# A change to a kernel

A Trainium2 kernel in Tile. Each change is traced through the code before it is run; then its result is given, and at the end why.

## The reference

~~~python
import numpy as np
def setup_inputs():
    B, N = 8, 2176
    return {
        "a": np.random.randn(B, N, N).astype(np.float32),
        "b": np.random.randn(B, N, N).astype(np.float32),
    }
def reference(a, b):
    prod = np.matmul(a, b)
    traces = np.diagonal(prod, axis1=1, axis2=2).sum(axis=-1)
    return traces.astype(np.float32)
import numpy as _np_drawn
_drawn = setup_inputs
def setup_inputs():
    _np_drawn.random.seed(228853995)
    return _drawn()
~~~

## The kernel

This version passes the check below.

~~~python
from contextlib import ExitStack
import concourse.bass as bass
import concourse.tile as tile
from concourse import mybir
from concourse._compat import with_exitstack
class Counted:
    def __init__(self, nc, name):
        self.sem, self.count = nc.alloc_semaphore(name), 0
    def by(self, ins, n=1):
        ins.then_inc(self.sem, n)
        self.count += n
        return self.count
@with_exitstack
def kernel_body(
    ctx: ExitStack,
    tc: tile.TileContext,
    a: bass.AP,
    b: bass.AP,
    out: bass.AP,
):
    nc = tc.nc
    P = 128
    BATCH, N, N2 = a.shape
    assert N == N2 and N % P == 0
    NT = N // P
    SIX, FIVE = 6, 5
    TWICE = 2 * SIX
    assert TWICE + FIVE == NT
    LAST = BATCH - 1
    bf16 = mybir.dt.bfloat16
    f32 = mybir.dt.float32
    MUL, ADD = mybir.AluOpType.mult, mybir.AluOpType.add
    SLOTS = 3
    HALF = 8 * P
    const = ctx.enter_context(tc.tile_pool(name="const", bufs=1))
    big = ctx.enter_context(tc.tile_pool(name="big", bufs=1))
    psum = ctx.enter_context(tc.tile_pool(name="psum", bufs=1, space=bass.MemoryType.PSUM))
    at = big.tile([P, NT, N], bf16, tag="at")
    a_six = big.tile([P, TWICE, N], bf16, tag="a_six")
    b_six = big.tile([P, TWICE, N], bf16, tag="b_six")
    five = big.tile([P, FIVE, N], bf16, tag="five")
    identity32 = const.tile([P, P], f32, tag="identity32")
    identity16 = const.tile([P, P], bf16, tag="identity16")
    ones = const.tile([P, 1], f32, tag="ones")
    sums = const.tile([P, 2 * LAST], f32, tag="sums")
    late = const.tile([P, 16], f32, tag="late")
    diagonal = const.tile([P, P], bf16, tag="diagonal")
    result = const.tile([P, BATCH], f32, tag="result")
    slots = [psum.tile([P, 8, P], f32, tag=f"aT{k}", name=f"aT{k}") for k in range(SLOTS)]
    trace_ps = psum.tile([P, P], f32, tag="trace")
    total = psum.tile([1, 2 * LAST + 16], f32, tag="total")
    groups = [(0, SIX), (SIX * P, SIX), (TWICE * P, FIVE)]
    def tiles_of(rows, start, m):
        words = rows.bitcast(f32)
        dst = at[:, :, start:start + P * m].rearrange("q v (p r) -> q v p r", r=m)
        pairs, singles = [], []
        for first, bm in groups:
            v = first // P
            if bm % 2 == 0:
                for t in range(bm // 2):
                    pairs.append((v + 2 * t, first // 2 + t, bm // 2))
            else:
                singles += [(v + r, first + r, bm) for r in range(bm)]
        for v, c0, step in pairs:
            yield (
                [(f32, r, words[:, r, c0:c0 + step * (P - 1) + 1:step]) for r in range(m)],
                dst[:, v:v + 2, :, :],
                lambda ps: ps[:, 0:m, :].bitcast(bf16).rearrange("q r (p s) -> q s p r", s=2),
            )
        each = 16 // m
        for at0 in range(0, len(singles), each):
            some = singles[at0:at0 + each]
            yield (
                [
                    (bf16, n * m + r, rows[:, r, c0:c0 + step * (P - 1) + 1:step])
                    for n, (_, c0, step) in enumerate(some) for r in range(m)
                ],
                dst[:, some[0][0]:some[0][0] + len(some), :, :],
                lambda ps, k=len(some): ps.bitcast(bf16).rearrange("q a b -> q (a b)")[
                    :, 0:k * m * P
                ].rearrange("q (n r p) -> q n p r", r=m, p=P),
            )
    six_tiles = [
        t for g in range(2)
        for t in tiles_of(a_six[:, g * SIX:(g + 1) * SIX, :], g * SIX * P, SIX)
    ]
    five_tiles = list(tiles_of(five, TWICE * P, FIVE))
    tiles = five_tiles + six_tiles
    EACH, HEAD = len(tiles), len(five_tiles)
    SECOND = HEAD + len(six_tiles) // 2
    on_vector = [n for n in range(EACH) if n % 4 == 2]
    on_scalar = [n for n in range(EACH) if n % 4 != 2]
    def flat(t):
        return t.rearrange("p r k -> p (r k)")
    def six(src):
        return src[0:TWICE * P, :].rearrange("(g p r) k -> p g (r k)", g=2, r=SIX)
    def rows_of(src, start, m, r0, r1):
        return src[start:start + P * m, :].rearrange("(p r) k -> p (r k)", r=m)[:, r0 * N:r1 * N]
    by_twos = "p (g r) k -> p g (r k)"
    def last_b(v):
        if v < TWICE:
            return b_six[:, v, :]
        return five[:, v - TWICE, :]
    class Piece:
        def __init__(self, v0, v1, lo=0, hi=N, parts=((0, P),)):
            self.v0, self.v1, self.lo, self.hi, self.parts = v0, v1, lo, hi, parts
            t, base = (b_six, 0) if v0 < TWICE else (five, TWICE)
            start, m = next((s, m) for s, m in groups if s <= v0 * P < s + m * P)
            r0, r1 = v0 - start // P, v1 - start // P
            assert r1 <= m and (v1 - v0 == 1 or (lo, hi) == (0, N))
            self.dst = flat(t[:, v0 - base:v1 - base, :])[:, lo:hi + (v1 - v0 - 1) * N]
            src = b[LAST, start:start + P * m, :].rearrange("(p r) k -> p (r k)", r=m)
            self.src = src[:, r0 * N + lo:(r1 - 1) * N + hi]
    pieces = [
        Piece(0, 3), Piece(3, 6), Piece(6, 9), Piece(9, 12), Piece(12, 14),
        Piece(14, 15), Piece(15, 16),
        Piece(16, 17, 4 * P, N), Piece(16, 17, P, 4 * P), Piece(16, 17, 0, P),
    ]
    shares = [
        (0, 3, 0, N), (3, 6, 0, N), (6, 9, 0, N), (9, 12, 0, N), (12, 13, 0, N), (14, 15, 0, N),
        (15, 16, HALF, N), (16, 17, 4 * P, 8 * P),
    ]
    with tc.tile_critical(no_gpsimd_drain=True) as section:
        def counted(name):
            return Counted(nc, name)
        d_a6, d_a5, d_b6, d_b5 = (counted(f"load_{x}") for x in ("a6", "a5", "b6", "b5"))
        d_half = [counted(f"half{g}") for g in range(2)]
        d_late = [counted(f"late{n}") for n in range(len(pieces))]
        zeros, ready = counted("zeros"), counted("ready")
        moved, made = nc.alloc_semaphore("moved"), nc.alloc_semaphore("made")
        free = [nc.alloc_semaphore(f"free{k}") for k in range(SLOTS)]
        scalar_done, vector_done = counted("scalar_done"), counted("vector_done")
        product, early, added = counted("product"), counted("early"), counted("added")
        parts, summed, resulted = counted("parts"), counted("summed"), counted("resulted")
        stored, idle = counted("stored"), nc.alloc_semaphore("idle")
        act, dve = nc.scalar, nc.vector
        words, middle = flat(b_six[:, 0:2, :].bitcast(f32)), N // 2
        row_in, row_cast = counted("row_in"), counted("row_cast")
        row_in.by(act.dma_start(out=words, in_=rows_of(a[0], TWICE * P, FIVE, 0, 1)), 16)
        act.wait_ge(row_in.sem, 16)
        row_cast.by(act.copy(out=five[:, 0, :middle], in_=words[:, :middle]))
        ready.by(dve.memset(ones, 1.0))
        for t in (identity32, identity16):
            zeros.by(dve.memset(t, 0.0))
        dve.wait_ge(row_in.sem, 16)
        row_cast.by(dve.tensor_copy(out=five[:, 0, middle:], in_=words[:, middle:]))
        gp = nc.gpsimd
        arrivals = []
        def fetch(count, dst, src, opens=0):
            reached = count.by(gp.dma_start(out=dst, in_=src), 16)
            if opens:
                arrivals.append((count.sem, reached, opens))
        for n in range(BATCH):
            if n == 0:
                fetch(d_a5, flat(five[:, 1:FIVE, :]), rows_of(a[0], TWICE * P, FIVE, 1, FIVE), 1)
            else:
                gp.wait_ge(product.sem, 2 * n - 1)
                fetch(d_a5, flat(five), rows_of(a[n], TWICE * P, FIVE, 0, FIVE), 1)
                gp.wait_ge(made, EACH * n)
            if n < LAST:
                fetch(d_a6, a_six.rearrange(by_twos, g=2), six(a[n]), 2)
            else:
                for g in range(2):
                    fetch(
                        d_half[g], flat(a_six[:, g * SIX:(g + 1) * SIX, :]),
                        rows_of(a[n], g * SIX * P, SIX, 0, SIX), 1,
                    )
            if n == 0:
                tc.wait_critical_data_deps()
                gp.wait_ge(zeros.sem, 2)
                for t in (identity32, identity16):
                    ready.by(gp.affine_select(
                        out=t, in_=t, compare_op=mybir.AluOpType.not_equal, fill=1.0, base=0,
                        pattern=[[-1, P]], channel_multiplier=1,
                    ))
            if n < LAST:
                gp.wait_ge(made, EACH * n + HEAD)
                fetch(d_b5, flat(five), rows_of(b[n], TWICE * P, FIVE, 0, FIVE))
                if n:
                    gp.wait_ge(product.sem, 2 * n)
                dst, src = b_six.rearrange(by_twos, g=2), six(b[n])
                fetch(d_b6, dst, src)
                continue
            gp.wait_ge(product.sem, 2 * n)
            for k, piece in enumerate(pieces):
                if piece.v0 == TWICE:
                    gp.wait_ge(made, EACH * n + HEAD)
                for p0, p1 in piece.parts:
                    fetch(d_late[k], piece.dst[p0:p1], piece.src[p0:p1])
        for _ in range(20):
            gp.sem_inc(idle)
        gp.drain()
        sp = nc.sync
        sp.wait_ge(row_cast.sem, 2)
        for sem, reached, opens in arrivals:
            sp.wait_ge(sem, reached)
            sp.sem_inc(moved, opens)
        pe = nc.tensor
        pe.addr_align(bass.FETCH_BLOCK_INSTRUCTIONS, offset=0, max_nops=0)
        pe.wait_ge(ready.sem, 3)
        for k in range(SLOTS):
            pe.sem_inc(free[k])
        with nc.Fori(0, BATCH, engines=(mybir.EngineType.PE,), hint_back_edge=True):
            for n, (moves, _, _) in enumerate(tiles):
                if n in (0, HEAD, SECOND):
                    pe.wait_ge(moved, 1).then_inc(moved, -1)
                ps = slots[n % SLOTS]
                pe.wait_ge(free[n % SLOTS], n // SLOTS + 1)
                for dtype, place, src in moves:
                    if dtype == f32:
                        last = pe.transpose(ps[:, place, :], src, identity32)
                    else:
                        ps16 = ps.bitcast(bf16).rearrange("q a b -> q (a b)")
                        last = pe.transpose(ps16[:, place * P:(place + 1) * P], src, identity16)
                last.then_inc(made, 1)
            for k in range(SLOTS):
                uses = len(range(k, EACH, SLOTS))
                pe.wait_ge(free[k], uses).then_inc(free[k], -uses)
        pe.wait_ge(product.sem, 2 * LAST)
        early.by(pe.matmul(total[:, 0:2 * LAST], ones, sums, start=True, stop=True))
        pe.wait_ge(scalar_done.sem, BATCH)
        pe.wait_ge(vector_done.sem, BATCH)
        work = []
        for k, piece in enumerate(pieces):
            for v in range(piece.v0, piece.v1):
                row = last_b(v)
                for c in range(piece.lo, piece.hi, P):
                    if not any(v0 <= v < v1 and lo <= c < hi for v0, v1, lo, hi in shares):
                        work.append((k, at[:, v, c:c + P], row[:, c:c + P]))
        waited = -1
        for w, (k, x, y) in enumerate(work):
            if k != waited:
                pe.wait_ge(d_late[k].sem, d_late[k].count)
                waited = k
            ins = pe.matmul(trace_ps, x, y, start=w == 0, stop=w == len(work) - 1)
        added.by(ins)
        for n in range(BATCH):
            for t in on_scalar:
                _, dst, view = tiles[t]
                if t == on_scalar[0] and n:
                    act.wait_ge(product.sem, 2 * n)
                act.wait_ge(made, EACH * n + t + 1)
                ins = act.copy(out=dst, in_=view(slots[t % SLOTS]))
                if t != on_scalar[-1]:
                    ins.then_inc(free[t % SLOTS], 1)
                else:
                    scalar_done.by(ins)
        def multiply_reduce(x, y, acc, out=None):
            return dve.tensor_tensor_reduce(
                out=x if out is None else out, in0=x, in1=y, scale=1.0, scalar=0.0,
                op0=MUL, op1=ADD, accum_out=acc,
            )
        for n in range(BATCH):
            for t in on_vector:
                _, dst, view = tiles[t]
                if t == on_vector[0] and n:
                    dve.wait_ge(product.sem, 2 * n)
                dve.wait_ge(made, EACH * n + t + 1)
                ins = dve.tensor_copy(out=dst, in_=view(slots[t % SLOTS]))
                if t != on_vector[-1]:
                    ins.then_inc(free[t % SLOTS], 1)
                else:
                    vector_done.by(ins)
            dve.wait_ge(vector_done.sem, n + 1).then_inc(free[on_vector[-1] % SLOTS], 1)
            if n == LAST:
                continue
            dve.wait_ge(scalar_done.sem, n + 1).then_inc(free[on_scalar[-1] % SLOTS], 1)
            for k, (load, full, t, v0) in enumerate((
                (d_b5, 16 * (n + 1), five, TWICE), (d_b6, 16 * (n + 1), b_six, 0),
            )):
                dve.wait_ge(load.sem, full)
                product.by(multiply_reduce(
                    flat(at[:, v0:v0 + t.shape[1], :]), flat(t), sums[:, 2 * n + k:2 * n + k + 1],
                ))
        dve.wait_ge(early.sem, 1)
        dve.reduce_sum(
            out=result[:1, 0:LAST],
            in_=total[:, 0:2 * LAST].rearrange("o (b n) -> o b n", n=2),
            axis=mybir.AxisListType.X,
        )
        copied = {2: EACH * LAST + SECOND + 8, 4: None}
        for cols, (v0, v1, lo, hi) in enumerate(shares):
            k = next(k for k, p in enumerate(pieces) if p.v0 <= v0 < p.v1 and p.lo <= lo < p.hi)
            assert v1 <= pieces[k].v1 and hi <= pieces[k].hi
            if copied.get(cols):
                dve.wait_ge(made, copied[cols])
            elif cols in copied:
                dve.wait_ge(scalar_done.sem, BATCH)
            dve.wait_ge(d_late[k].sem, d_late[k].count)
            if v1 - v0 > 1:
                x, y = flat(at[:, v0:v1, :]), flat(b_six[:, v0:v1, :])
            else:
                x, y = at[:, v0, lo:hi], last_b(v0)[:, lo:hi]
            parts.by(multiply_reduce(x, y, late[:, cols:cols + 1]))
        cols = len(shares)
        dve.wait_ge(added.sem, 1)
        parts.by(multiply_reduce(identity32, trace_ps, late[:, cols:cols + 1], out=diagonal))
        cols += 1
        pe.wait_ge(parts.sem, cols)
        summed.by(pe.matmul(
            total[:, 2 * LAST:2 * LAST + cols], ones, late[:, :cols], start=True, stop=True,
        ))
        dve.wait_ge(summed.sem, 1)
        resulted.by(dve.reduce_sum(
            out=result[:1, LAST:], in_=total[:, 2 * LAST:2 * LAST + cols],
            axis=mybir.AxisListType.X,
        ))
        act.wait_ge(resulted.sem, 1)
        stored.by(act.dma_start(
            out=out.rearrange("(a b) -> a b", a=1), in_=result[:1, :],
        ), 16)
    landed = gp.to_reg(16)
    awaited = gp.wait_ge(stored.sem, landed).then_inc(stored.sem, 1)
    tc.add_manual_dep(
        awaited.ins, section.name,
        mybir.DependencyInfo(mybir.DependencyClass.NoSync, mybir.DependencyReason.DATA),
    )
_INS = ['a', 'b']
_OUTS = [((8,), 'float32')]
def kernel(**inputs):
    import numpy as _np
    import concourse.bacc as _bacc
    import concourse.tile as _tile
    from concourse import mybir as _mybir
    from concourse.bass_utils import run_bass_kernel_spmd as _run
    nc = _bacc.Bacc("TRN2", target_bir_lowering=False, num_devices=1)
    arrays, args = {}, []
    for name in _INS:
        a = _np.ascontiguousarray(inputs[name])
        if a.dtype.kind in "iu":
            a = a.astype(_np.int64)
        arrays[f"in_{name}_dram"] = a
        args.append(nc.dram_tensor(f"in_{name}_dram", a.shape, _mybir.dt.from_np(a.dtype), kind="ExternalInput").ap())
    for i, (shape, dtype) in enumerate(_OUTS):
        dt = _mybir.dt.from_np(_np.dtype(dtype))
        args.append(nc.dram_tensor(f"out_{i}_dram", shape, dt, kind="ExternalOutput").ap())
    with _tile.TileContext(nc) as tc:
        kernel_body(tc, *args)
    r = _run(nc, [arrays], core_ids=[0])
    got = tuple(r.results[0][f"out_{i}_dram"] for i in range(len(_OUTS)))
    return got[0]
~~~

## The check

Each version is built for the chip and then run in the instruction-level simulator with its race detector on. The run must end, and the outputs must be finite and agree with the reference within bounds. A version can fail by a data race, a semaphore race, a deadlock, NaN or inf, wrong values, a read of memory that it has not written, or a refusal by the build. The simulator fills memory that was never written with NaN and refuses most reads of bytes that still belong to an earlier tile. Tile gives a tile its slot at its first write; tiles of one tag take their slots in the order in which the code first writes them, while other ready work may be reordered; a deadlock over slots is found when the kernel is built.

## Change 1, to the kernel above

~~~diff
--- before.py
+++ after.py
@@ -27,28 +27,31 @@
     TWICE = 2 * SIX
     assert TWICE + FIVE == NT
     LAST = BATCH - 1
+    A_FIVE, A_SIXES = 0, (FIVE * P, FIVE * P + SIX * P)
+    CUT = A_SIXES[1]
     bf16 = mybir.dt.bfloat16
     f32 = mybir.dt.float32
     MUL, ADD = mybir.AluOpType.mult, mybir.AluOpType.add
-    SLOTS = 3
+    SLOTS, PRODUCTS = 3, 3
     HALF = 8 * P
     const = ctx.enter_context(tc.tile_pool(name="const", bufs=1))
     big = ctx.enter_context(tc.tile_pool(name="big", bufs=1))
     psum = ctx.enter_context(tc.tile_pool(name="psum", bufs=1, space=bass.MemoryType.PSUM))
     at = big.tile([P, NT, N], bf16, tag="at")
-    a_six = big.tile([P, TWICE, N], bf16, tag="a_six")
+    a_six = big.tile([P, SIX, N], bf16, tag="a_six")
+    a_five = big.tile([P, FIVE, N], bf16, tag="a_five")
     b_six = big.tile([P, TWICE, N], bf16, tag="b_six")
-    five = big.tile([P, FIVE, N], bf16, tag="five")
+    b_five = big.tile([P, FIVE, N], bf16, tag="b_five")
     identity32 = const.tile([P, P], f32, tag="identity32")
     identity16 = const.tile([P, P], bf16, tag="identity16")
     ones = const.tile([P, 1], f32, tag="ones")
-    sums = const.tile([P, 2 * LAST], f32, tag="sums")
+    sums = const.tile([P, PRODUCTS * LAST], f32, tag="sums")
     late = const.tile([P, 16], f32, tag="late")
     diagonal = const.tile([P, P], bf16, tag="diagonal")
     result = const.tile([P, BATCH], f32, tag="result")
     slots = [psum.tile([P, 8, P], f32, tag=f"aT{k}", name=f"aT{k}") for k in range(SLOTS)]
     trace_ps = psum.tile([P, P], f32, tag="trace")
-    total = psum.tile([1, 2 * LAST + 16], f32, tag="total")
+    total = psum.tile([1, PRODUCTS * LAST + 16], f32, tag="total")
     groups = [(0, SIX), (SIX * P, SIX), (TWICE * P, FIVE)]
     def tiles_of(rows, start, m):
         words = rows.bitcast(f32)
@@ -80,16 +83,14 @@
                     :, 0:k * m * P
                 ].rearrange("q (n r p) -> q n p r", r=m, p=P),
             )
-    six_tiles = [
-        t for g in range(2)
-        for t in tiles_of(a_six[:, g * SIX:(g + 1) * SIX, :], g * SIX * P, SIX)
-    ]
-    five_tiles = list(tiles_of(five, TWICE * P, FIVE))
-    tiles = five_tiles + six_tiles
+    five_tiles = list(tiles_of(a_five, A_FIVE, FIVE))
+    six_tiles = [list(tiles_of(a_six, start, SIX)) for start in A_SIXES]
+    tiles = five_tiles + six_tiles[0] + six_tiles[1]
     EACH, HEAD = len(tiles), len(five_tiles)
-    SECOND = HEAD + len(six_tiles) // 2
-    on_vector = [n for n in range(EACH) if n % 4 == 2]
-    on_scalar = [n for n in range(EACH) if n % 4 != 2]
+    SECOND = HEAD + len(six_tiles[0])
+    assert len(six_tiles[0]) % SLOTS == 0
+    on_vector = [n for n in range(EACH) if n % 4 == 3]
+    on_scalar = [n for n in range(EACH) if n % 4 != 3]
     def flat(t):
         return t.rearrange("p r k -> p (r k)")
     def six(src):
@@ -100,11 +101,11 @@
     def last_b(v):
         if v < TWICE:
             return b_six[:, v, :]
-        return five[:, v - TWICE, :]
+        return b_five[:, v - TWICE, :]
     class Piece:
         def __init__(self, v0, v1, lo=0, hi=N, parts=((0, P),)):
             self.v0, self.v1, self.lo, self.hi, self.parts = v0, v1, lo, hi, parts
-            t, base = (b_six, 0) if v0 < TWICE else (five, TWICE)
+            t, base = (b_six, 0) if v0 < TWICE else (b_five, TWICE)
             start, m = next((s, m) for s, m in groups if s <= v0 * P < s + m * P)
             r0, r1 = v0 - start // P, v1 - start // P
             assert r1 <= m and (v1 - v0 == 1 or (lo, hi) == (0, N))
@@ -112,19 +113,26 @@
             src = b[LAST, start:start + P * m, :].rearrange("(p r) k -> p (r k)", r=m)
             self.src = src[:, r0 * N + lo:(r1 - 1) * N + hi]
     pieces = [
-        Piece(0, 3), Piece(3, 6), Piece(6, 9), Piece(9, 12), Piece(12, 14),
+        Piece(0, 3), Piece(3, 5), Piece(5, 6), Piece(6, 9), Piece(9, 12), Piece(12, 14),
         Piece(14, 15), Piece(15, 16),
         Piece(16, 17, 4 * P, N), Piece(16, 17, P, 4 * P), Piece(16, 17, 0, P),
     ]
+    BEFORE, LEAVE = 2, 8
     shares = [
-        (0, 3, 0, N), (3, 6, 0, N), (6, 9, 0, N), (9, 12, 0, N), (12, 13, 0, N), (14, 15, 0, N),
-        (15, 16, HALF, N), (16, 17, 4 * P, 8 * P),
+        (0, 0, 3, 0, CUT), (1, 3, 5, 0, CUT), (2, 5, 6, 0, CUT), (2, 0, 6, CUT, N),
+        (3, 6, 9, 0, N), (4, 9, 11, 0, N), (6, 14, 15, 0, N), (7, 15, 16, HALF, N),
+        (8, 16, 17, 4 * P, 8 * P),
     ]
+    def on_vector_engine(v, c):
+        return any(v0 <= v < v1 and lo <= c < hi for _, v0, v1, lo, hi in shares)
+    words, middle = flat(b_six[:, 0:2, :].bitcast(f32)), N // 2
+    nc.scalar.dma_start(out=words, in_=rows_of(a[0], A_FIVE, FIVE, 0, 1))
+    nc.scalar.copy(out=a_five[:, 0, :middle], in_=words[:, :middle])
+    nc.vector.tensor_copy(out=a_five[:, 0, middle:], in_=words[:, middle:])
     with tc.tile_critical(no_gpsimd_drain=True) as section:
         def counted(name):
             return Counted(nc, name)
         d_a6, d_a5, d_b6, d_b5 = (counted(f"load_{x}") for x in ("a6", "a5", "b6", "b5"))
-        d_half = [counted(f"half{g}") for g in range(2)]
         d_late = [counted(f"late{n}") for n in range(len(pieces))]
         zeros, ready = counted("zeros"), counted("ready")
         moved, made = nc.alloc_semaphore("moved"), nc.alloc_semaphore("made")
@@ -133,38 +141,39 @@
         product, early, added = counted("product"), counted("early"), counted("added")
         parts, summed, resulted = counted("parts"), counted("summed"), counted("resulted")
         stored, idle = counted("stored"), nc.alloc_semaphore("idle")
-        act, dve = nc.scalar, nc.vector
-        words, middle = flat(b_six[:, 0:2, :].bitcast(f32)), N // 2
-        row_in, row_cast = counted("row_in"), counted("row_cast")
-        row_in.by(act.dma_start(out=words, in_=rows_of(a[0], TWICE * P, FIVE, 0, 1)), 16)
-        act.wait_ge(row_in.sem, 16)
-        row_cast.by(act.copy(out=five[:, 0, :middle], in_=words[:, :middle]))
-        ready.by(dve.memset(ones, 1.0))
-        for t in (identity32, identity16):
-            zeros.by(dve.memset(t, 0.0))
-        dve.wait_ge(row_in.sem, 16)
-        row_cast.by(dve.tensor_copy(out=five[:, 0, middle:], in_=words[:, middle:]))
+        class Stay:
+            def __init__(self, which):
+                self.which, self.eng = which, nc.engines[which]
+                self.regs = nc.alloc_registers(f"stay_{which.name}", engines=(which,))
+                nc.regs_mov(self.regs, 0)
+                self.head = f"stay_{which.name}_head"
+                self.eng.br(self.head)
+                nc.switch_bb(self.head)
+            def mark(self):
+                self.at = self.eng.mark_branch_hint_location()
+            def end(self):
+                after = f"stay_{self.which.name}_after"
+                self.eng.br_lt(self.regs, 0, on_true=self.head, on_false=after).branch_hint(self.at)
+                nc.switch_bb(after)
         gp = nc.gpsimd
+        gp_stays = Stay(mybir.EngineType.Pool)
+        gp_stays.mark()
         arrivals = []
-        def fetch(count, dst, src, opens=0):
+        def fetch(count, dst, src, opens=False):
             reached = count.by(gp.dma_start(out=dst, in_=src), 16)
             if opens:
-                arrivals.append((count.sem, reached, opens))
+                arrivals.append((count.sem, reached))
+        def fetch_six(n, g):
+            fetch(d_a6, flat(a_six), rows_of(a[n], A_SIXES[g], SIX, 0, SIX), True)
+        def fetch_pieces(some):
+            for k in some:
+                fetch(d_late[k], pieces[k].dst, pieces[k].src)
         for n in range(BATCH):
-            if n == 0:
-                fetch(d_a5, flat(five[:, 1:FIVE, :]), rows_of(a[0], TWICE * P, FIVE, 1, FIVE), 1)
-            else:
-                gp.wait_ge(product.sem, 2 * n - 1)
-                fetch(d_a5, flat(five), rows_of(a[n], TWICE * P, FIVE, 0, FIVE), 1)
+            r0 = 0 if n else 1
+            fetch(d_a5, flat(a_five[:, r0:, :]), rows_of(a[n], A_FIVE, FIVE, r0, FIVE), True)
+            if n:
                 gp.wait_ge(made, EACH * n)
-            if n < LAST:
-                fetch(d_a6, a_six.rearrange(by_twos, g=2), six(a[n]), 2)
-            else:
-                for g in range(2):
-                    fetch(
-                        d_half[g], flat(a_six[:, g * SIX:(g + 1) * SIX, :]),
-                        rows_of(a[n], g * SIX * P, SIX, 0, SIX), 1,
-                    )
+            fetch_six(n, 0)
             if n == 0:
                 tc.wait_critical_data_deps()
                 gp.wait_ge(zeros.sem, 2)
@@ -173,51 +182,72 @@
                         out=t, in_=t, compare_op=mybir.AluOpType.not_equal, fill=1.0, base=0,
                         pattern=[[-1, P]], channel_multiplier=1,
                     ))
+            else:
+                gp.wait_ge(product.sem, PRODUCTS * n - 1)
             if n < LAST:
-                gp.wait_ge(made, EACH * n + HEAD)
-                fetch(d_b5, flat(five), rows_of(b[n], TWICE * P, FIVE, 0, FIVE))
-                if n:
-                    gp.wait_ge(product.sem, 2 * n)
-                dst, src = b_six.rearrange(by_twos, g=2), six(b[n])
-                fetch(d_b6, dst, src)
-                continue
-            gp.wait_ge(product.sem, 2 * n)
-            for k, piece in enumerate(pieces):
-                if piece.v0 == TWICE:
-                    gp.wait_ge(made, EACH * n + HEAD)
-                for p0, p1 in piece.parts:
-                    fetch(d_late[k], piece.dst[p0:p1], piece.src[p0:p1])
+                fetch(d_b6, b_six.rearrange(by_twos, g=2), six(b[n]))
+            else:
+                fetch_pieces(range(BEFORE))
+            gp.wait_ge(made, EACH * n + SECOND)
+            fetch_six(n, 1)
+            if n:
+                gp.wait_ge(product.sem, PRODUCTS * n)
+            if n < LAST:
+                fetch(d_b5, flat(b_five), rows_of(b[n], TWICE * P, FIVE, 0, FIVE))
+            else:
+                fetch_pieces(range(BEFORE, len(pieces)))
         for _ in range(20):
             gp.sem_inc(idle)
         gp.drain()
         sp = nc.sync
-        sp.wait_ge(row_cast.sem, 2)
-        for sem, reached, opens in arrivals:
+        for sem, reached in arrivals:
             sp.wait_ge(sem, reached)
-            sp.sem_inc(moved, opens)
+            sp.sem_inc(moved, 1)
         pe = nc.tensor
-        pe.addr_align(bass.FETCH_BLOCK_INSTRUCTIONS, offset=0, max_nops=0)
+        class Loop:
+            def __init__(self, name, turns):
+                self.name, self.turns = name, turns
+                self.regs = nc.alloc_registers(name, engines=(mybir.EngineType.PE,))
+                nc.regs_mov(self.regs, 0)
+                pe.br(f"{name}_head")
+                nc.switch_bb(f"{name}_head")
+            def mark(self):
+                self.at = pe.mark_branch_hint_location()
+            def end(self):
+                nc.regs_alu(self.regs, self.regs, 1, op=ADD)
+                pe.br_lt(
+                    self.regs, self.turns, on_true=f"{self.name}_head", on_false=f"{self.name}_end",
+                ).branch_hint(self.at)
+                nc.switch_bb(f"{self.name}_end")
+        def transposes(some, base):
+            pe.wait_ge(moved, 1).then_inc(moved, -1)
+            uses = [0] * SLOTS
+            for n, (moves, _, _) in enumerate(some):
+                k = (base + n) % SLOTS
+                uses[k] += 1
+                pe.wait_ge(free[k], uses[k])
+                for dtype, place, src in moves:
+                    if dtype == f32:
+                        last = pe.transpose(slots[k][:, place, :], src, identity32)
+                    else:
+                        ps16 = slots[k].bitcast(bf16).rearrange("q a b -> q (a b)")
+                        last = pe.transpose(ps16[:, place * P:(place + 1) * P], src, identity16)
+                last.then_inc(made, 1)
+            for k in range(SLOTS):
+                pe.sem_inc(free[k], -uses[k])
         pe.wait_ge(ready.sem, 3)
         for k in range(SLOTS):
             pe.sem_inc(free[k])
-        with nc.Fori(0, BATCH, engines=(mybir.EngineType.PE,), hint_back_edge=True):
-            for n, (moves, _, _) in enumerate(tiles):
-                if n in (0, HEAD, SECOND):
-                    pe.wait_ge(moved, 1).then_inc(moved, -1)
-                ps = slots[n % SLOTS]
-                pe.wait_ge(free[n % SLOTS], n // SLOTS + 1)
-                for dtype, place, src in moves:
-                    if dtype == f32:
-                        last = pe.transpose(ps[:, place, :], src, identity32)
-                    else:
-                        ps16 = ps.bitcast(bf16).rearrange("q a b -> q (a b)")
-                        last = pe.transpose(ps16[:, place * P:(place + 1) * P], src, identity16)
-                last.then_inc(made, 1)
-            for k in range(SLOTS):
-                uses = len(range(k, EACH, SLOTS))
-                pe.wait_ge(free[k], uses).then_inc(free[k], -uses)
-        pe.wait_ge(product.sem, 2 * LAST)
-        early.by(pe.matmul(total[:, 0:2 * LAST], ones, sums, start=True, stop=True))
+        batches = Loop("batches", BATCH)
+        transposes(five_tiles, 0)
+        halves = Loop("halves", 2)
+        halves.mark()
+        transposes(six_tiles[0], HEAD)
+        halves.end()
+        batches.mark()
+        batches.end()
+        pe.wait_ge(product.sem, PRODUCTS * LAST)
+        early.by(pe.matmul(total[:, 0:PRODUCTS * LAST], ones, sums, start=True, stop=True))
         pe.wait_ge(scalar_done.sem, BATCH)
         pe.wait_ge(vector_done.sem, BATCH)
         work = []
@@ -225,90 +255,117 @@
             for v in range(piece.v0, piece.v1):
                 row = last_b(v)
                 for c in range(piece.lo, piece.hi, P):
-                    if not any(v0 <= v < v1 and lo <= c < hi for v0, v1, lo, hi in shares):
+                    if not on_vector_engine(v, c):
                         work.append((k, at[:, v, c:c + P], row[:, c:c + P]))
-        waited = -1
+        waited, left = -1, None
         for w, (k, x, y) in enumerate(work):
+            if k >= LEAVE and left is None:
+                pe.wait_ge(parts.sem, len(shares) - 1)
+                left = 1
             if k != waited:
                 pe.wait_ge(d_late[k].sem, d_late[k].count)
                 waited = k
             ins = pe.matmul(trace_ps, x, y, start=w == 0, stop=w == len(work) - 1)
         added.by(ins)
+        act = nc.scalar
+        act_stays = Stay(mybir.EngineType.Activation)
+        act_stays.mark()
         for n in range(BATCH):
             for t in on_scalar:
                 _, dst, view = tiles[t]
                 if t == on_scalar[0] and n:
-                    act.wait_ge(product.sem, 2 * n)
+                    act.wait_ge(product.sem, PRODUCTS * n)
                 act.wait_ge(made, EACH * n + t + 1)
                 ins = act.copy(out=dst, in_=view(slots[t % SLOTS]))
                 if t != on_scalar[-1]:
                     ins.then_inc(free[t % SLOTS], 1)
                 else:
                     scalar_done.by(ins)
+        dve = nc.vector
+        dve_stays = Stay(mybir.EngineType.DVE)
+        dve_stays.mark()
+        ready.by(dve.memset(ones, 1.0))
+        for t in (identity32, identity16):
+            zeros.by(dve.memset(t, 0.0))
         def multiply_reduce(x, y, acc, out=None):
             return dve.tensor_tensor_reduce(
                 out=x if out is None else out, in0=x, in1=y, scale=1.0, scalar=0.0,
                 op0=MUL, op1=ADD, accum_out=acc,
             )
-        for n in range(BATCH):
-            for t in on_vector:
+        def copies(n, some):
+            for t in some:
                 _, dst, view = tiles[t]
                 if t == on_vector[0] and n:
-                    dve.wait_ge(product.sem, 2 * n)
+                    dve.wait_ge(product.sem, PRODUCTS * n)
                 dve.wait_ge(made, EACH * n + t + 1)
                 ins = dve.tensor_copy(out=dst, in_=view(slots[t % SLOTS]))
                 if t != on_vector[-1]:
                     ins.then_inc(free[t % SLOTS], 1)
                 else:
                     vector_done.by(ins)
+        def late_part(cols):
+            k, v0, v1, lo, hi = shares[cols]
+            dve.wait_ge(d_late[k].sem, d_late[k].count)
+            if v1 - v0 > 1:
+                x, y = at[:, v0:v1, lo:hi], b_six[:, v0:v1, lo:hi]
+            else:
+                x, y = at[:, v0, lo:hi], last_b(v0)[:, lo:hi]
+            parts.by(multiply_reduce(x, y, late[:, cols:cols + 1]))
+        first = [t for t in on_vector if t < SECOND]
+        second = [t for t in on_vector if t >= SECOND]
+        for n in range(LAST):
+            def product_of(k, load, x, y):
+                dve.wait_ge(load.sem, 16 * (n + 1))
+                at_col = PRODUCTS * n + k
+                product.by(multiply_reduce(x, y, sums[:, at_col:at_col + 1]))
+            copies(n, first)
+            dve.wait_ge(made, EACH * n + SECOND)
+            product_of(0, d_b6, at[:, 0:TWICE, 0:CUT], b_six[:, :, 0:CUT])
+            copies(n, second)
             dve.wait_ge(vector_done.sem, n + 1).then_inc(free[on_vector[-1] % SLOTS], 1)
-            if n == LAST:
-                continue
             dve.wait_ge(scalar_done.sem, n + 1).then_inc(free[on_scalar[-1] % SLOTS], 1)
-            for k, (load, full, t, v0) in enumerate((
-                (d_b5, 16 * (n + 1), five, TWICE), (d_b6, 16 * (n + 1), b_six, 0),
-            )):
-                dve.wait_ge(load.sem, full)
-                product.by(multiply_reduce(
-                    flat(at[:, v0:v0 + t.shape[1], :]), flat(t), sums[:, 2 * n + k:2 * n + k + 1],
-                ))
+            product_of(1, d_b6, at[:, 0:TWICE, CUT:N], b_six[:, :, CUT:N])
+            product_of(2, d_b5, flat(at[:, TWICE:NT, :]), flat(b_five))
+        copies(LAST, first)
         dve.wait_ge(early.sem, 1)
         dve.reduce_sum(
             out=result[:1, 0:LAST],
-            in_=total[:, 0:2 * LAST].rearrange("o (b n) -> o b n", n=2),
+            in_=total[:, 0:PRODUCTS * LAST].rearrange("o (b n) -> o b n", n=PRODUCTS),
             axis=mybir.AxisListType.X,
         )
-        copied = {2: EACH * LAST + SECOND + 8, 4: None}
-        for cols, (v0, v1, lo, hi) in enumerate(shares):
-            k = next(k for k, p in enumerate(pieces) if p.v0 <= v0 < p.v1 and p.lo <= lo < p.hi)
-            assert v1 <= pieces[k].v1 and hi <= pieces[k].hi
-            if copied.get(cols):
-                dve.wait_ge(made, copied[cols])
-            elif cols in copied:
-                dve.wait_ge(scalar_done.sem, BATCH)
-            dve.wait_ge(d_late[k].sem, d_late[k].count)
-            if v1 - v0 > 1:
-                x, y = flat(at[:, v0:v1, :]), flat(b_six[:, v0:v1, :])
-            else:
-                x, y = at[:, v0, lo:hi], last_b(v0)[:, lo:hi]
-            parts.by(multiply_reduce(x, y, late[:, cols:cols + 1]))
+        dve.wait_ge(made, EACH * LAST + SECOND)
+        late_part(0)
+        late_part(1)
+        copies(LAST, second[:1])
+        late_part(2)
+        copies(LAST, second[1:])
+        dve.wait_ge(made, EACH * BATCH)
+        for cols in range(3, 6):
+            late_part(cols)
+        dve.wait_ge(scalar_done.sem, BATCH)
+        for cols in range(6, len(shares)):
+            late_part(cols)
         cols = len(shares)
         dve.wait_ge(added.sem, 1)
         parts.by(multiply_reduce(identity32, trace_ps, late[:, cols:cols + 1], out=diagonal))
         cols += 1
         pe.wait_ge(parts.sem, cols)
         summed.by(pe.matmul(
-            total[:, 2 * LAST:2 * LAST + cols], ones, late[:, :cols], start=True, stop=True,
+            total[:, PRODUCTS * LAST:PRODUCTS * LAST + cols], ones, late[:, :cols], start=True, stop=True,
         ))
         dve.wait_ge(summed.sem, 1)
         resulted.by(dve.reduce_sum(
-            out=result[:1, LAST:], in_=total[:, 2 * LAST:2 * LAST + cols],
+            out=result[:1, LAST:], in_=total[:, PRODUCTS * LAST:PRODUCTS * LAST + cols],
             axis=mybir.AxisListType.X,
         ))
+        dve_stays.end()
         act.wait_ge(resulted.sem, 1)
         stored.by(act.dma_start(
             out=out.rearrange("(a b) -> a b", a=1), in_=result[:1, :],
         ), 16)
+        act_stays.end()
+        gp.wait_ge(resulted.sem, 1)
+        gp_stays.end()
     landed = gp.to_reg(16)
     awaited = gp.wait_ge(stored.sem, landed).then_inc(stored.sem, 1)
     tc.add_manual_dep(
~~~

### Trace

1. Hunks in order.
- Constants: `A_FIVE`=0, `A_SIXES`=(640, 1408), `CUT`=1408, `PRODUCTS`=3.
- Tiles: `a_six` shrinks to 6 rows; `five` splits into `a_five` and `b_five`; `sums` has 21 columns, `total` 37.
- `tiles` = five + six[0] + six[1]; `on_vector` becomes n%4==3.
- `last_b` and `Piece` use `b_five`; 11 pieces, 9 `shares` with a piece index; the first-row load and casts move before the critical section.
- `d_half`, `row_in`, `row_cast` go; `Stay` blocks are added for Pool, ACT, DVE.
- GpSimd loads are reordered; `a_six` is loaded twice per batch; `moved` gets +1 per arrival.
- PE: `Fori` becomes nested `Loop`s; `free` is decremented by a bare `sem_inc`; a `parts` wait enters the work loop.
- DVE: memsets move; three products per batch; late parts are interleaved with copies; the `Stay`s end.

2. Counts. `tiles_of` gives 6 pair tiles plus the 5 singles grouped by `each = 16 // m`. For m=5, each=3, so 6+2=8 tiles. For m=6, each=2, so 6+3=9. HEAD=8, SECOND=17, EACH=26. `on_vector`=[3,7,11,15,19,23], `first`=[3,7,11,15], `second`=[19,23], `on_scalar[-1]`=25. Tile 16 belongs to ACT (16%4=0).

3. SBUF. One row is 2176×2=4352 B. Before: 17+12+12+5=46 rows. After: 17+6+5+12+5=45 rows. The total shrinks, and `total` at 37 fp32 stays within one bank.

4. Slots in the `halves` loop. The second trip uses k=(8+n)%3; the consumer of tile 17+n uses (17+n)%3, which is equal because 9%3=0. Both trips read the same `a_six` addresses, so reusing `six_tiles[0]` is right. Is the `halves` counter reset per batch? `regs_mov(self.regs, 0)` sits after `batches_head`, so it runs on every batch trip.

5. `free` accounting. Each slot starts at 1. Five tiles, base 0: uses are 3,3,2. Slot 0 waits ≥1, ≥2, ≥3 for tiles 0, 3, 6, then gets −3. At that point the value is 3, or 4 if tile 6 is already copied; after both updates it is 1. The next use, tile 9, waits ≥1, which needs the copy of tile 6. The arithmetic holds. The decrement is now unordered with that last increment, where the old form was `wait_ge(free[k], uses).then_inc(free[k], -uses)`. That form also decremented at value `uses` while the last copy's increment could be outstanding, and additions commute, so each wait is still met by one definite copy. Across batches, tile 23 (slot 2) and tile 25 (slot 1) are freed by DVE after `vector_done` and `scalar_done`; tile 24 by ACT.

6. `moved`. Arrivals per batch are a5, a6, a6, consumed by three `transposes` calls in that order. `d_a6` reaches 16, then 32; the second load is issued only after `made ≥ 26n+17`, which needs the first to have landed. One DMA is in flight per semaphore, so the counts are unambiguous.

7. Reloads. `a_five` for batch n has no wait of its own, but GpSimd passed `gp.wait_ge(made, EACH * n + SECOND)` in batch n−1, which covers tiles 0–7. `fetch_six(n, 0)` follows `made ≥ 26n`; `fetch_six(n, 1)` follows `made ≥ 26n+17`. `b_six` follows `product ≥ 3n−1` (products 0 and 1 of batch n−1 read it); `b_five` follows `product ≥ 3n`. At n=0 the `b_six` load follows `tc.wait_critical_data_deps()`, meant to cover the casts out of `words`; its effect for instructions before the section is not printed. No cycle: product 0 needs `made ≥ 17` and `d_b6`, issued before GpSimd's wait on 17.

8. The new early product, batch 0:
`copies(n, first)`
`dve.wait_ge(made, EACH * n + SECOND)`
`product_of(0, d_b6, at[:, 0:TWICE, 0:CUT], b_six[:, :, 0:CUT])`
It reads, and with `out=x` rewrites, `at` rows 0–11, columns 0–1407. Those columns come from the five group (0–639) and six[0] (640–1407). Rows 0–11 are the pair tiles: tiles 0–5 and 8–13. ACT writes tiles 0,1,2,4,5,8,9,10,12,13; DVE writes 3 and 11.

9. Does `made ≥ 17` cover those ACT copies? `made` counts transposes, not copies, so coverage runs only through `free`. `made`=17 means tile 16's transposes are complete. Tile 16 uses slot (8+8)%3=1, third use in the trip (tiles 10, 13, 16), waiting `free[1] ≥ 3`. After the −3 of the five call, `free[1]` is 1 once tile 7 is copied, 2 after tile 10, 3 after tile 13. So the copy of tile 13 has completed, its increment being attached to the copy. Tile 15 (slot 0) needed tile 12's copy, tile 14 (slot 2) tile 11's. Earlier tiles chain the same way per slot. All writers of the region are ordered. The uncopied tiles 14–16 are singles writing rows 12–16, outside the read. This suspicion closes on `pe.wait_ge(free[k], uses[k])`.

10. DVE's own copies of tiles 3 and 11 carry `free` increments that PE waited on before `made` reached 17, so the same-engine read is ordered too. Product 0 covers columns below 1408; later ACT copies write columns 1408 up or rows 12–16, disjoint. Product 1 and 2 follow `vector_done` and `scalar_done`. Do `scalar_done` from tile 25 cover tile 24? The Trainium skill (PSUM — Partial Sum Buffer) states ScalarE's queue is strict FIFO; tile 24 precedes 25 there. Next-batch copies follow `product ≥ 3n`, raised by in-order DVE products.

11. Last batch. `late_part(0..2)` read rows 0–5, columns <1408, after `made ≥ 182+17`: covered as in step 9. Parts 3–5 follow `made ≥ 208`: tile 25 needed tile 22's copy, tile 24 tile 21's, tile 23 tile 20's. Pair tiles of six[1] are 17–22, and tile 19 was needed by tile 22. Covered. Share 3, `(2, 0, 6, CUT, N)`, reads `b_six` rows 0–5: pieces 0, 1, 2, each waited earlier. Share 5 reads rows 9–10 of piece 4 (9–12). Share 6: piece 6 is row 14; share 7: piece 7 row 15; share 8: piece 8 is row 16 from column 512. Indices agree.

12. PE work. Rows 0–10 are all shared. PE takes row 11, rows 12–13, row 15 columns <1024, row 16 outside 512–1023: disjoint from the in-place DVE writes and complete in coverage. `parts ≥ 8` needs shares 0–7, which depend on loads and `early` only, so no cycle. The ten columns fit `late`. DVE's first `reduce_sum` on `total` precedes the parts PE awaits before `summed`. `copies(LAST, first)` before `early`: `early` is issued by PE only after the batch loop ends.

13. That last fact needs following. DVE in batch 7: `copies(LAST, first)`, then `dve.wait_ge(early.sem, 1)`, and only afterwards `copies(LAST, second[:1])` and `second[1:]`. PE issues `early.by(pe.matmul(...))` after `batches.end()`, so after tile 25 of batch 7. Tile 22 uses slot (8+5)%3=1 on the second trip and waits `free[1] ≥ 2`: uses there are tiles 19, 22, 25, and the value reaches 2 only by the copy of tile 19. Tile 19 is `second[0]`, a DVE copy placed after the wait on `early`. PE waits for DVE's copy; DVE waits for PE's `early`. ACT increments `free[1]` only for tiles 22 and later, after `made`. In the old code all DVE copies of the last batch preceded the `early` wait.

14. Weighing. Batches 0–6 show no certain race; the bare decrement of `free` and the `Stay` blocks are possible objections only. The cycle of step 13 holds on every schedule: PE stops at tile 22 of batch 7 with `made`=204, DVE stops at `early`. The forecast is a deadlock.

Verdict before the run: it deadlocks (chance of passing: 3 in 100).

### Result

The version deadlocked.

~~~text
DeadlockException: Deadlock detected!
simulate(): machine quiescent with 44 timeline(s) still parked — deadlock:
  core 0 I-1023: parked on SemWait { wait: SyncWait { sync_type: semaphore, id: 129, ant_name: Some("resulted"), wait_mode: sem_ge_imm, wait_value: Some(1), wait_reg: None }, receive_overhead_ns: 8 }
  core 0 I-1121: parked on SemWait { wait: SyncWait { sync_type: semaphore, id: 138, ant_name: Some("Activation_sequencer_49"), wait_mode: sem_ge_imm, wait_value: Some(1), wait_reg: None }, receive_overhead_ns: 0 }
  core 0 I-357: parked on SemWait { wait: SyncWait { sync_type: semaphore, id: 120, ant_name: Some("free1"), wait_mode: sem_ge_imm, wait_value: Some(2), wait_reg: None }, receive_overhead_ns: 29 }
~~~

## Trying a fix

Step 13 found it: I-357's wait for `free1` at 2 fits tile 22, and `resulted` at 1 is downstream of the stopped DVE. A repair must put tile 19's copy before the `early` wait; moving wait and reduction behind all last-batch copies keeps the interleaving.

~~~diff
--- before.py
+++ after.py
@@ -328,4 +328,10 @@
             product_of(2, d_b5, flat(at[:, TWICE:NT, :]), flat(b_five))
         copies(LAST, first)
+        dve.wait_ge(made, EACH * LAST + SECOND)
+        late_part(0)
+        late_part(1)
+        copies(LAST, second[:1])
+        late_part(2)
+        copies(LAST, second[1:])
         dve.wait_ge(early.sem, 1)
         dve.reduce_sum(
@@ -334,10 +340,4 @@
             axis=mybir.AxisListType.X,
         )
-        dve.wait_ge(made, EACH * LAST + SECOND)
-        late_part(0)
-        late_part(1)
-        copies(LAST, second[:1])
-        late_part(2)
-        copies(LAST, second[1:])
         dve.wait_ge(made, EACH * BATCH)
         for cols in range(3, 6):
~~~

Tiles 19 and 23 are copied before DVE waits on `early`, so PE can finish batch 7 and issue it. The reduction still precedes parts 3 onward, hence the `summed` matmul that PE issues after `parts` reaches 10. `parts` at 8 also comes after `early`, so no new cycle appears. No count or space changes. The remaining risk is a fault the deadlock hid, chiefly a semaphore race over the bare decrement of `free` or the `Stay` branches. Chance of passing: 80 in 100.

The patched version passed the check.

The run confirms that the cycle is gone and that no second fault stood behind it in the simulator; the patched version was not run on a chip. The patch cures the fault. It gives up having the reduction before parts 0 to 2, and parts 3 to 5 still wait for `early`. "A repair must put tile 19's copy before" is too strict: with tile 19 given to ScalarE, no VectorE copy that the loop needs would stand behind the wait. If VectorE keeps tile 19, the wait could stand directly after `copies(LAST, second[:1])`, because no later transpose needs the slot of tile 23.

## Why change 1 failed

The rule comes from the code: TensorE issues `early.by(pe.matmul(...))` only after `batches.end()`, so no VectorE copy that the loop needs may stand behind `dve.wait_ge(early.sem, 1)`. The original kernel has the same wait, protected by its place after every VectorE copy of the last batch.

A chip would hang too (not run): the Trainium skill, "Debugging Trainium Hangs", names unsatisfiable semaphore waits as a cause of hangs.

The trace in hindsight. Step 13 decided it, with the right cause, semaphore and value.

Step 9, "uncopied tiles 14–16": tile 15 is in `first`, so VectorE issues its copy before the product.

Step 12, "depend on loads and `early` only": those shares also follow `made` at 199 and 208, and shares 6 and 7 follow `scalar_done` at 8.

Step 13, "ACT increments `free[1]` only for tiles 22 and later": ScalarE also increments it for tiles 1, 4, 10, 13 and 16, and tile 25's copy raises `scalar_done` instead. The cycle stands.

Step 7 rested on `tc.wait_critical_data_deps()`, whose effect is not printed. The patched version keeps it, the bare `free` decrement and the `Stay` blocks, so the checker accepts them.

To carry over. When a change splits an engine's slot-freeing copies and places a wait between them, find where the awaited increment is issued. If the producer issues it only after a loop that needs the later copies to free its slots, the two engines wait on each other.
